# A change to a kernel

A Trainium2 kernel in Tile. Each change is traced through the code before it is run; then its result is given, and at the end why.

## The inputs

From the reference program:

~~~python
D_MODEL = 1024
BATCH = 1
SEQ = 256
DEPTH = 2
N_MEM = 256
EPS = 1e-6
ROPE_THETA = 10000.0
Q_BLOCK = 128
HY_CH = D_MODEL // 2
HY_ORDER = 2
HY_EMB = 33
HY_BANDS = (HY_EMB - 1) // 2
HY_FFN = 64
HY_FAST_PCT = 0.3
HY_SLOW_PCT = 1.5
HY_TARGET = 1e-2
MLA_HEADS = 8
MLA_NOPE = 64
MLA_ROPE = 32
MLA_V = 64
MLA_QK = MLA_NOPE + MLA_ROPE
MLA_Q_RANK = D_MODEL // 4
MLA_KV_RANK = D_MODEL // 8
IN_EVEN = (HY_ORDER + 1) * HY_CH + MLA_Q_RANK + MLA_KV_RANK + MLA_ROPE
MIX_EVEN = HY_CH + MLA_HEADS * MLA_V
DIFF_HEADS = 8
DIFF_HD = D_MODEL // DIFF_HEADS // 2
SUBLN_EPS = 1e-5
X_HEADS = 4
X_HD = D_MODEL // X_HEADS
D_FF = 4 * D_MODEL
N_EVEN = (DEPTH + 1) // 2
N_ODD = DEPTH // 2
kernel_name = "hybrid_hyena_mla_diffattn_encoder"
~~~

The reference program's inputs, by name, type and shape:

~~~text
x: float32 [1, 256, 1024]
mem: float32 [1, 256, 1024]
ev_w_in: float32 [1, 1024, 1952]
ev_conv_w: float32 [1, 3, 1536]
ev_conv_b: float32 [1, 1536]
hy_w1: float32 [1, 33, 64]
hy_b1: float32 [1, 64]
hy_w2: float32 [1, 64, 64]
hy_b2: float32 [1, 64]
hy_w3: float32 [1, 64, 2048]
hy_freq: float32 [1, 64]
hy_skip: float32 [1, 2, 512]
mla_q_norm: float32 [1, 256]
mla_w_uq: float32 [1, 256, 768]
mla_kv_norm: float32 [1, 128]
mla_w_ukv: float32 [1, 128, 1024]
ev_w_out: float32 [1, 1024, 1024]
od_w_qkv: float32 [1, 1024, 3072]
dif_lq1: float32 [1, 64]
dif_lk1: float32 [1, 64]
dif_lq2: float32 [1, 64]
dif_lk2: float32 [1, 64]
dif_subln: float32 [1, 128]
od_w_out: float32 [1, 1024, 1024]
norm_mix: float32 [2, 1024]
norm_cross: float32 [2, 1024]
norm_mlp: float32 [2, 1024]
xa_wq: float32 [2, 1024, 1024]
xa_wkv: float32 [2, 1024, 2048]
xa_wo: float32 [2, 1024, 1024]
mlp_up: float32 [2, 1024, 4096]
mlp_down: float32 [2, 4096, 1024]
mem_norm: float32 [1024]
final_norm: float32 [1024]
~~~

## The kernel

This version passes the check below. Parts that the changes do not touch are left out, as marked.

~~~python
import math
from contextlib import ExitStack
import numpy as np
import concourse.bass as bass
import concourse.tile as tile
from concourse import mybir
from concourse._compat import with_exitstack
F32 = mybir.dt.float32
BF16 = mybir.dt.bfloat16
F32R = mybir.dt.float32r
AF = mybir.ActivationFunctionType
ALU = mybir.AluOpType
AX = mybir.AxisListType
P = 128
D = 1024
EPS = 1e-6
# ... lines 17 to 21 left out
C2 = float(np.float32(TWO_PI - C1))
C3 = float(np.float32(TWO_PI - C1 - C2))
PI_LO = 3.1415925
@with_exitstack
def tile_encoder(ctx: ExitStack, tc: tile.TileContext, a: dict, out: bass.AP):
    nc = tc.nc
    PSUM = bass.MemoryType.PSUM
    count = [0]
    def T(pool, shape, dt, tag, **kw):
        count[0] += 1
        return pool.tile(shape, dt, tag=tag, name=f"{tag}_{count[0]}", **kw)
    def pool(name, stack=ctx, **kw):
        return stack.enter_context(tc.tile_pool(name=name, bufs=1, **kw))
    cst = pool("cst")
    ps = pool("ps", space=PSUM)
    cur = {}
# ... lines 38 to 63 stand in the diff
    def split(hi, lo, src):
        nc.scalar.copy(hi, src)
        nc.vector.tensor_tensor(lo, src, hi.bitcast(F32), op=ALU.subtract)
    def mm3(o, l, r, first, last):
        (lh, ll), (rh, rl) = l, r
        nc.tensor.matmul(o, lh, rh, start=first, stop=False)
# ... lines 70 to 76 stand in the diff
        for t in range(2):
            nc.sync.dma_start(dst[t], xv[t])
    def const(p_, name, shape, src=None):
# ... lines 80 to 145 stand in the diff
        for k in range(nk):
            for t in range(2):
                sl = (slice(None), k0 + k, slice(t * P, (t + 1) * P))
                mm3(banks[t][:, :n], (hh[sl], hl[sl]), (wh[:, k, :], wl[:, k, :]),
                    first and k == 0, last and k == nk - 1)
# ... lines 151 to 160 stand in the diff
                    kk = 4 * i + k
                    mm3(bank[:, c * 256:(c + 1) * 256], (wh[sl], wl[sl]), (hh[:, kk, :], hl[:, kk, :]),
                        kk == 0 and c == 0, kk == 7 and c == 1)
# ... lines 164 to 203 stand in the diff
            nc.vector.scalar_tensor_tensor(y, k, -c, y, op0=ALU.mult, op1=ALU.add)
# ... lines 205 to 301 stand in the diff
    CM, SM = rope[:, :, 0:32], rope[:, :, 32:64]
    for t in range(2):
        ln = t2()
        ssq = col(2)
        nc.scalar.activation(ln[:, :256], lat[t][:, :256], AF.Square, accum_out=ssq[:, 0:1])
        nc.scalar.activation(ln[:, 256:384], lat[t][:, 256:384], AF.Square, accum_out=ssq[:, 1:2])
        rq = rstd_of(ssq[:, 0:1], 1, 256, EPS)
        rk = rstd_of(ssq[:, 1:2], 1, 128, EPS)
        nc.vector.scalar_tensor_tensor(ln[:, :256], lat[t][:, :256], rq, gq[:, :256], op0=ALU.mult, op1=ALU.mult)
        nc.vector.scalar_tensor_tensor(ln[:, 256:384], lat[t][:, 256:384], rk, gq[:, 256:], op0=ALU.mult, op1=ALU.mult)
        kp = T(ep, [P, 96], F32, "kp", bufs=2)
        nc.gpsimd.memset(kp[:, :64], 0.0)
        kr = lat[t][:, 384:416]
        tmp = T(ep, [P, 32], F32, "kptmp", bufs=2)
        nc.vector.tensor_tensor(tmp[:, :16], kr[:, 16:], SM[:, t, :16], op=ALU.mult)
# ... lines 317 to 323 stand in the diff
        sl = (slice(None), slice(0, 3), slice(t * P, (t + 1) * P))
# ... lines 325 to 367 stand in the diff
        cb = CM[:, t, :].unsqueeze(1).to_broadcast([P, 8, 32])
        nc.vector.tensor_tensor(tmp[:, :, :16], qp[:, :, 16:], SM[:, t, :16].unsqueeze(1).to_broadcast([P, 8, 16]), op=ALU.mult)
        nc.vector.tensor_tensor(tmp[:, :, 16:], qp[:, :, :16], SM[:, t, 16:].unsqueeze(1).to_broadcast([P, 8, 16]), op=ALU.mult)
# ... lines 371 to 394 stand in the diff
                nc.tensor.transpose(b[:96, c * 256 + t * P:c * 256 + (t + 1) * P], qsb[t][:, hd * 96:(hd + 1) * 96], ident)
# ... lines 396 to 408 stand in the diff
        r0 = 64 * (hd % 2)
        for m in range(2):
# ... lines 411 to 509 stand in the diff
            ul = T(mp, [P, 4, 256], F32R, "ul", bufs=2)
            for j in range(2):
                b = wk()
                proj_w(h, a["mlp_up"][l, 2 * f + j], b)
                r, sq = t2(), t2()
                nc.scalar.activation(r, b, AF.Relu)
                nc.vector.tensor_tensor(sq, r, r, op=ALU.mult)
# ... lines 517 to 541 stand in the diff
    ls = T(op, [P, 2], F32, "ls")
    nc.vector.reduce_sum(ls, lp, axis=AX.X)
    le = T(op, [P, 2], F32, "le")
    nc.scalar.activation(le, ls, AF.Exp)
    nlam = T(op, [P, 1], F32, "nlam")
# ... lines 547 to 565 stand in the diff
        for t in range(2):
# ... lines 567 to 577 stand in the diff
    def od_head(j, c):
        q, k = qkT[0, j], qkT[1, j]
        av = t2()
        a3 = v3(av, 2)
        es_, rs = [], []
        for m in range(2):
            b = wk()
            r0 = 64 * m
# ... lines 586 to 592 stand in the diff
        nc.vector.tensor_scalar(nr, rs[1], nlam, None, op0=ALU.mult)
        for t in range(2):
            nc.vector.tensor_scalar(es_[0][:, t, :], es_[0][:, t, :], rs[0][:, t:t + 1], None, op0=ALU.mult)
            nc.vector.scalar_tensor_tensor(a3[:, t, :], es_[1][:, t, :], nr[:, t:t + 1], es_[0][:, t, :],
# ... lines 597 to 603 stand in the diff
            for m in range(2):
                nc.tensor.matmul(ob[:, t * P:(t + 1) * P], aT[:, m, t * P:(t + 1) * P], vo[j][:, m, c * P:(c + 1) * P],
                                 start=m == 0, stop=m == 1)
            nc.scalar.activation(on[:, t, :], ob[:, t * P:(t + 1) * P], AF.Square, accum_out=ssq[:, t:t + 1])
        r = rstd_of(ssq, 2, P, SUBLN_EPS)
        for t in range(2):
            nc.vector.tensor_scalar(on[:, t, :], ob[:, t * P:(t + 1) * P], r[:, t:t + 1], None, op0=ALU.mult)
            nc.tensor.transpose(ob[:, 256 + t * P:256 + (t + 1) * P], on[:, t, :], ident)
        hd = 4 * j + c
        nc.scalar.activation(cat[0][:, hd, :], ob[:, 256:], AF.Identity, bias=zero, scale=gsub)
        nc.vector.scalar_tensor_tensor(cat[1][:, hd, :], ob[:, 256:], gsub, cat[0][:, hd, :].bitcast(F32),
# ... lines 615 to 645 stand in the diff
    t = np.linspace(0.0, 1.0, 256, dtype=f)[:, None]
    w = f(2.0 * math.pi / 256) * np.arange(256, dtype=f)[:, None]
    bands = np.linspace(1e-4, 15, 16, dtype=f)[None, :]
    feats = np.concatenate([t, np.cos(bands * w), -np.sin(bands * w)], axis=-1).astype(f)
    deltas = np.linspace(math.log(1e-2) / 1.5, math.log(1e-2) / 0.3, 512, dtype=f)
    win = np.exp(-t * np.abs(deltas)[None, :]).astype(f)
    ropes = []
    for dim in (32, 64):
        inv = f(10000.0) ** (-np.arange(0, dim, 2, dtype=f) / f(dim))
        ang = np.arange(256, dtype=f)[:, None] * inv[None, :].astype(f)
        c, s = np.cos(ang), np.sin(ang)
        ropes += [np.concatenate([c, c], 1), np.concatenate([-s, s], 1)]
    rope = np.concatenate(ropes, 1)[tok].reshape(2, P, 192).transpose(1, 0, 2)
    th = np.pi * (np.arange(128, dtype=np.float64) + 0.5) / 256.0
    e, o = tok[:128].astype(np.float64), tok[128:].astype(np.float64)
# ... lines 661 to 663 left out
    dft = np.stack(mats, axis=1)
    c = {
        "c_ident": np.eye(P),
        "c_feats": feats[tok].T,
        "c_win": win[tok].reshape(2, P, 512).transpose(1, 0, 2),
        "c_rope": rope,
        "c_dft": dft,
    }
    return {k: np.ascontiguousarray(v, dtype=f) for k, v in c.items()}
def _layout(i):
    def cols256(w):
        n = w.shape[-1] // 256
        return w.reshape(2, 4, P, n, 256).transpose(3, 0, 2, 1, 4).reshape(n, 2, P, 1024)
    def cols512(w):
        n = w.shape[-1] // 512
        return w.reshape(4, 2, P, n, 512).transpose(3, 0, 2, 1, 4).reshape(n, 4, P, 1024)
    def rows(w):
        return w.reshape(-1, P, 1024)
# ... lines 682 to 687 stand in the diff
        "mem": i["mem"][0],
        "w_hy": cols256(w_in[:, :1536]),
        "w_lat": w_in[:, 1536:].reshape(4, 2, P, 416).transpose(0, 2, 1, 3).reshape(4, P, 832),
        "conv": conv.reshape(4, 12, P).transpose(2, 0, 1),
        "hy_w1": i["hy_w1"][0],
        "hy_w2": i["hy_w2"][0],
        "hy_w3": i["hy_w3"][0],
        "hy_fb": np.stack([i["hy_b1"][0], i["hy_b2"][0], i["hy_freq"][0]], axis=1),
        "hy_skip": i["hy_skip"],
        "mla_q_norm": i["mla_q_norm"][0],
        "mla_kv_norm": i["mla_kv_norm"][0],
        "w_uq": i["mla_w_uq"][0].reshape(2, P, 768),
        "w_ukv": i["mla_w_ukv"][0],
        "w_out_ev": rows(i["ev_w_out"][0]),
        "od_w_qkv": cols512(i["od_w_qkv"][0]),
# ... lines 703 to 718 stand in the diff
    return {k: np.ascontiguousarray(v) for k, v in d.items()}
def kernel(**inputs):
    import concourse.bacc as _bacc
    from concourse.bass_utils import run_bass_kernel_spmd as _run
    data = _layout({k: np.asarray(v) for k, v in inputs.items()})
    data.update(_constants())
    nc = _bacc.Bacc("TRN2", target_bir_lowering=False, num_devices=1)
    arrays, aps = {}, {}
    for name, arr in data.items():
        arrays[f"in_{name}_dram"] = arr
        aps[name] = nc.dram_tensor(f"in_{name}_dram", arr.shape, mybir.dt.from_np(arr.dtype), kind="ExternalInput").ap()
    o = nc.dram_tensor("out_0_dram", (256, D), F32, kind="ExternalOutput").ap()
    with tile.TileContext(nc) as tc:
# ... lines 732 to 734 left out
~~~

## The check

Each version is built for the chip and then run in the instruction-level simulator with its race detector on. The run must end, and the outputs must be finite and agree with the reference within bounds. A version can fail by a data race, a semaphore race, a deadlock, NaN or inf, wrong values, a read of memory that it has not written, or a refusal by the build. The simulator fills memory that was never written with NaN and refuses most reads of bytes that still belong to an earlier tile. Tile gives a tile its slot at its first write; tiles of one tag take their slots in the order in which the code first writes them, while other ready work may be reordered; a deadlock over slots is found when the kernel is built.

## Change 1, to the kernel above

~~~diff
--- before.py
+++ after.py
@@ -38,26 +38,29 @@
     def phase(stack, raw, w, n8, n4, n2):
         cur.update(wp=pool("wp", stack, reuse_waits="tile"), ring=pool("ring", stack, reuse_waits="tile"),
                    raw=raw, w=w, n8=n8, n4=n4, n2=n2)
-    def acc():
-        return T(ps, [P, 512], F32, "acc", bufs=4)
+    def hb():
+        return T(ps, [P, 512], F32, "h", bufs=4)
     def wk():
-        return T(ps, [P, 512], F32, "wk", bufs=2)
+        return T(ps, [P, 512], F32, "b", bufs=3)
     def fl():
-        return T(ps, [P, 512], F32, "fl", bufs=2)
+        return T(ps, [P, 512], F32, "f", bufs=1)
     def t8(dt=F32):
         return T(cur["ring"], [P, 2048], dt, "t8", bufs=cur["n8"])
     def t4(dt=F32):
         return T(cur["ring"], [P, 1024], dt, "t4", bufs=cur["n4"])
     def t2(n=512):
         return T(cur["ring"], [P, 512], F32, "t2", bufs=cur["n2"])[:, :n]
+    def h2(n=512):
+        return T(ep, [P, 512], F32, "h2", bufs=8)[:, :n]
     def col(n=1):
         return T(cst, [P, n], F32, f"col{n}", bufs=16)
     def v3(t, k):
         return t.rearrange("p (k n) -> p k n", k=k)
-    def weight(src, cols=1024):
-        raw = T(cur["wp"], [P, 1024], F32, "raw", bufs=cur["raw"])[:, :cols]
-        hi = T(cur["wp"], [P, 1024], F32R, "whi", bufs=cur["w"])[:, :cols]
-        lo = T(cur["wp"], [P, 1024], F32R, "wlo", bufs=cur["w"])[:, :cols]
+    def weight(src, cols=1024, side=False):
+        wp_, x, nr, nw = (rp, "f", 1, 2) if side else (cur["wp"], "w", cur["raw"], cur["w"])
+        raw = T(wp_, [P, 1024], F32, x + "raw", bufs=nr)[:, :cols]
+        hi = T(wp_, [P, 1024], F32R, x + "hi", bufs=nw)[:, :cols]
+        lo = T(wp_, [P, 1024], F32R, x + "lo", bufs=nw)[:, :cols]
         nc.sync.dma_start(raw, src)
         split(hi, lo, raw)
         return hi, lo
@@ -70,7 +73,7 @@
         nc.tensor.matmul(o, lh, rl, start=False, stop=False)
         nc.tensor.matmul(o, ll, rh, start=False, stop=last)
     es = ExitStack()
-    phase(es, 4, 4, 2, 4, 10)
+    phase(es, 3, 4, 2, 3, 5)
     ep = pool("ep", es)
     xv = a["x"].rearrange("(m two) d -> two m d", two=2)
     def load_x(dst):
@@ -80,66 +83,56 @@
         t = T(p_, shape, F32, name)
         nc.sync.dma_start(t, a[name] if src is None else src)
         return t
-    def gain(src):
-        g = t4()
-        nc.sync.dma_start(g, src.partition_broadcast(P))
-        return g
+    warm = T(cst, [P, P], F32, "warm")
+    nc.gpsimd.memset(warm, 0.0)
+    wb = wk()
+    for i in range(24):
+        nc.tensor.matmul(wb[:, :P], warm, warm, start=True, stop=True)
     xt = [t4(), t4()]
     load_x(xt)
-    g_mix0 = gain(a["norm_mix"][0])
     ident = const(cst, "c_ident", [P, P])
+    gcol = const(cst, "gcol", [P, 7, 8])
     featsT = const(ep, "c_feats", [33, 256])
     w1 = const(ep, "hy_w1", [33, 64])
     w2 = const(ep, "hy_w2", [64, 64])
     fb = const(ep, "hy_fb", [64, 3])
-    win = v3(t4(), 2)
-    nc.sync.dma_start(win, a["c_win"])
-    w3 = [T(cur["wp"], [P, 1024], F32, "raw", bufs=cur["raw"]) for _ in range(2)]
-    for o in range(2):
-        nc.sync.dma_start(w3[o][:64, :], a["hy_w3"][:, o * 1024:(o + 1) * 1024])
-    dft = const(ep, "c_dft", [P, 10, P])
-    skip = v3(t4(), 2)[0:1]
-    nc.sync.dma_start(skip, a["hy_skip"])
     conv = const(ep, "conv", [P, 4, 12])
-    rope = const(cst, "c_rope", [P, 2, 192])
-    gq = T(ep, [P, 384], F32, "gq")
-    nc.sync.dma_start(gq[:, :256], a["mla_q_norm"].partition_broadcast(P))
-    nc.sync.dma_start(gq[:, 256:], a["mla_kv_norm"].partition_broadcast(P))
-    lamv = const(cst, "dif_l", [P, 4, 64], a["dif_l"].partition_broadcast(P))
-    subln = const(cst, "dif_subln", [P, 1])
-    mhalf = T(cst, [P, 16], F32, "mhalf")
+    mhalf = T(cst, [P, 2], F32, "mhalf")
     nc.gpsimd.memset(mhalf, -0.5)
     zero = T(cst, [P, 1], F32, "zero")
     nc.gpsimd.memset(zero, 0.0)
     junk = T(cst, [P, D], BF16, "junk")
-    CE, SE, CO, SO, NCO, NSO = (dft[:, i, :] for i in range(6))
-    GC = [dft[:, 6, :], dft[:, 8, :]]
-    GS = [dft[:, 7, :], dft[:, 9, :]]
     def rstd_of(ssq, n, dim, eps):
         r = col(n)
         nc.gpsimd.tensor_scalar(r, ssq, 1.0 / dim, eps, op0=ALU.mult, op1=ALU.add)
         r2 = col(n)
         nc.gpsimd.tensor_tensor(r2, r, mhalf[:, :n], op=ALU.pow)
         return r2
-    def norm_t(src, g, dst=None):
-        xn = t4() if dst is None else dst
-        ssq = col()
-        nc.scalar.activation(junk, src, AF.Square, accum_out=ssq)
-        r = rstd_of(ssq, 1, D, EPS)
-        nc.vector.scalar_tensor_tensor(xn, src, r, g, op0=ALU.mult, op1=ALU.mult)
-        return xn
-    def tr_split(xn, hi, lo, t, nk=8):
-        for j in range(0, nk, 4):
+    def tr_split(x, gi, hi, lo, t):
+        for j in range(0, 8, 4):
             b = wk()
             for k in range(4):
-                nc.tensor.transpose(b[:, k * P:(k + 1) * P], xn[:, (j + k) * P:(j + k + 1) * P], ident)
-            sl = (slice(None), slice(j, j + 4), slice(t * P, (t + 1) * P))
-            split(hi[sl], lo[sl], v3(b, 4))
-    def norm_T(g, inplace=False):
+                nc.tensor.transpose(b[:, k * P:(k + 1) * P], x[:, (j + k) * P:(j + k + 1) * P], ident)
+            for k in range(4):
+                sl = (slice(None), j + k, slice(t * P, (t + 1) * P))
+                g = gcol[:, gi, j + k:j + k + 1]
+                src = b[:, k * P:(k + 1) * P]
+                nc.scalar.activation(hi[sl], src, AF.Identity, bias=zero, scale=g)
+                nc.vector.scalar_tensor_tensor(lo[sl], src, g, hi[sl].bitcast(F32), op0=ALU.mult, op1=ALU.subtract)
+    def normed(x, gi, hi, lo, t):
+        ssq = col()
+        nc.scalar.activation(junk, x, AF.Square, accum_out=ssq)
+        r = rstd_of(ssq, 1, D, EPS)
+        nc.vector.tensor_scalar(x, x, r, None, op0=ALU.mult)
+        tr_split(x, gi, hi, lo, t)
+    def gained_T(gi):
         hi, lo = v3(t8(F32R), 8), v3(t8(F32R), 8)
         for t in range(2):
-            tr_split(norm_t(xt[t], g, xt[t] if inplace else None), hi, lo, t)
-        return hi, lo
+            tr_split(xt[t], gi, hi, lo, t)
+        ssq = col(2)
+        for t in range(2):
+            nc.scalar.activation(junk, xt[t], AF.Square, accum_out=ssq[:, t:t + 1])
+        return (hi, lo), ssq
     def proj_x(h, half, k0, nk, n, banks, first, last):
         hh, hl = h
         wh, wl = (v3(z[:, :nk * n], nk) for z in half)
@@ -151,10 +144,10 @@
     def proj_xs(h, src, n, banks):
         for q in range(4):
             proj_x(h, weight(src[q], 2 * n), 2 * q, 2, n, banks, q == 0, q == 3)
-    def proj_w(h, src, bank):
+    def proj_w(h, src, bank, side=False):
         hh, hl = h
         for i in range(2):
-            wh, wl = (v3(z, 4) for z in weight(src[i]))
+            wh, wl = (v3(z, 4) for z in weight(src[i], side=side))
             for c in range(2):
                 for k in range(4):
                     sl = (slice(None), k, slice(c * P, (c + 1) * P))
@@ -164,40 +157,47 @@
     def proj_down(h, hks, src, wks, banks, first, last, by_t=False):
         ws = [weight(src[k]) for k in wks]
         n = len(wks)
-        order = [(i, t) for t in range(2) for i in range(n)] if by_t else [(i, t) for i in range(n) for t in range(2)]
-        for i, t in order:
+        if by_t:
+            order = [(i, t, c) for t in range(2) for c in range(2) for i in range(n)]
+        else:
+            order = [(i, t, c) for i in range(n) for t in range(2) for c in range(2)]
+        for i, t, c in order:
             wh, wl = ws[i]
             sl = (slice(None), hks[i], slice(t * P, (t + 1) * P))
-            for c in range(2):
-                cs = slice(c * 512, (c + 1) * 512)
-                mm3(banks[t][c], (h[0][sl], h[1][sl]), (wh[:, cs], wl[:, cs]), first and i == 0, last and i == n - 1)
-    def residual(banks):
+            cs = slice(c * 512, (c + 1) * 512)
+            mm3(banks[t][c], (h[0][sl], h[1][sl]), (wh[:, cs], wl[:, cs]), first and i == 0, last and i == n - 1)
+    def residual(banks, scale=None):
         for t in range(2):
             for n in range(2):
                 s = xt[t][:, n * 512:(n + 1) * 512]
-                nc.vector.tensor_tensor(s, banks[t][n], s, op=ALU.add)
+                if scale is None:
+                    nc.vector.tensor_tensor(s, banks[t][n], s, op=ALU.add)
+                else:
+                    nc.vector.scalar_tensor_tensor(s, banks[t][n], scale[:, t:t + 1], s, op0=ALU.mult, op1=ALU.add)
     memT = [v3(T(cst, [P, 2048], F32R, f"memT{i}"), 8) for i in range(2)]
-    kTm = T(cst, [P, 8, 256], F32, "kTm")
-    vm = T(cst, [P, 2, D], F32, "vm")
-    def kv_units(l):
-        def ku(u):
-            b = fl()
-            proj_w(memT, a["xa_wk"][l, u], b)
-            nc.scalar.copy(kTm[:, 2 * u:2 * u + 2, :], v3(b, 2))
-        def vu(u):
-            banks = [fl(), fl()]
-            proj_xs(memT, a["xa_wv"][l, u], 512, banks)
-            for t in range(2):
-                nc.scalar.copy(vm[:, t, u * 512:(u + 1) * 512], banks[t])
-        return [lambda u=u: ku(u) for u in range(4)] + [lambda u=u: vu(u) for u in range(2)]
-    units = []
-    def fill(n):
-        for _ in range(min(n, len(units))):
-            units.pop(0)()
+    def mem_k(l, u):
+        b = fl()
+        proj_w(memT, a["xa_wk"][l, u], b, side=True)
+        k = T(rp, [P, 2, 256], F32, "kTm", bufs=3)
+        nc.scalar.copy(k, v3(b, 2))
+        return k
+    def mem_v(l, u):
+        b = fl()
+        for i in range(2):
+            wh, wl = (v3(z, 4) for z in weight(a["xa_wv"][l, u, i], side=True))
+            for k in range(4):
+                kk = 4 * i + k
+                for t in range(2):
+                    sl = (slice(None), kk, slice(t * P, (t + 1) * P))
+                    mm3(b[:, t * 256:(t + 1) * 256], (memT[0][sl], memT[1][sl]), (wh[:, k, :], wl[:, k, :]),
+                        kk == 0 and t == 0, kk == 7 and t == 1)
+        v = T(rp, [P, 2, 256], F32, "vm", bufs=3)
+        nc.scalar.copy(v, v3(b, 2))
+        return v
     def sin_of(b, bias, dst):
-        y = t2(256)[:64]
+        y = h2(256)[:64]
         nc.vector.tensor_scalar(y, b, bias, fb[:, 2:3], op0=ALU.add, op1=ALU.mult)
-        k = t2(256)[:64]
+        k = h2(256)[:64]
         nc.vector.tensor_scalar(k, y, 1.0 / TWO_PI, MAGIC, op0=ALU.mult, op1=ALU.add)
         nc.vector.tensor_scalar(k, k, MAGIC, None, op0=ALU.subtract)
         for c in (C1, C2, C3):
@@ -205,97 +205,152 @@
         nc.vector.tensor_scalar(y, y, PI_LO, -PI_LO, op0=ALU.min, op1=ALU.max)
         nc.scalar.activation(dst, y, AF.Sin)
     KF = []
-    def filters():
-        aT = v3(t2(), 2)[:64]
-        b = fl()
+    aT = T(ep, [64, 2, 256], F32, "aT")
+    def filter_features():
+        b = hb()
         nc.tensor.matmul(b[:64, :256], w1, featsT, start=True, stop=True)
         sin_of(b[:64, :256], fb[:, 0:1], aT[:, 0, :])
-        b = fl()
+        b = hb()
         nc.tensor.matmul(b[:64, :256], w2, aT[:, 0, :], start=True, stop=True)
         sin_of(b[:64, :256], fb[:, 1:2], aT[:, 1, :])
-        for o in range(2):
-            sd = []
-            for j in range(2):
-                hw = []
-                for d in range(2):
-                    b = fl()
-                    nc.tensor.matmul(b, aT[:, 1, j * P:(j + 1) * P], w3[o][:64, d * 512:(d + 1) * 512],
-                                     start=True, stop=True)
-                    w = t2()
-                    nc.vector.tensor_tensor(w, b, win[:, j, :], op=ALU.mult)
-                    hw.append(w)
-                if j == 0:
-                    nc.vector.memset(hw[1][0:1, :], 0.0)
-                s, d = t2(), t2()
-                nc.vector.tensor_tensor(s, hw[0], hw[1], op=ALU.add)
-                nc.vector.tensor_tensor(d, hw[0], hw[1], op=ALU.subtract)
-                if j == 0:
-                    nc.vector.tensor_tensor(s[0:1, :], s[0:1, :], skip[:, o, :], op=ALU.add)
-                sd.append((s, d))
-            ks = []
-            for i, (me, mo) in enumerate(((CE, CO), (SE, SO), (CE, NCO), (SE, NSO))):
-                b = acc()
-                nc.tensor.matmul(b, me, sd[0][i % 2], start=True, stop=False)
-                nc.tensor.matmul(b, mo, sd[1][i % 2], start=False, stop=True)
-                k = T(ep, [P, 512], F32, f"kf{o}{i}")
-                nc.scalar.copy(k, b)
-                ks.append(k)
-            KF.append(ks)
+    def filters(o):
+        w3 = t4()[:64]
+        nc.sync.dma_start(w3, a["hy_w3"][:, o * 1024:(o + 1) * 1024])
+        sd = []
+        for j in range(2):
+            hw = []
+            for d in range(2):
+                b = hb()
+                nc.tensor.matmul(b, aT[:, 1, j * P:(j + 1) * P], w3[:, d * 512:(d + 1) * 512], start=True, stop=True)
+                w = h2()
+                nc.vector.tensor_tensor(w, b, win[:, j, :], op=ALU.mult)
+                hw.append(w)
+            if j == 0:
+                nc.vector.memset(hw[1][0:1, :], 0.0)
+            d = h2()
+            nc.vector.tensor_tensor(d, hw[0], hw[1], op=ALU.subtract)
+            s = hw[0]
+            nc.vector.tensor_tensor(s, s, hw[1], op=ALU.add)
+            if j == 0:
+                nc.vector.tensor_tensor(s[0:1, :], s[0:1, :], skip[o], op=ALU.add)
+            sd.append((s, d))
+        ks = []
+        for i, (me, mo) in enumerate(((CE, CO), (SE, SO), (CE, NCO), (SE, NSO))):
+            b = hb()
+            nc.tensor.matmul(b, me, sd[0][i % 2], start=True, stop=False)
+            nc.tensor.matmul(b, mo, sd[1][i % 2], start=False, stop=True)
+            k = T(ep, [P, 512], F32, f"kf{o}{i}")
+            nc.scalar.copy(k, b)
+            ks.append(k)
+        KF.append(ks)
     def spectrum(o, z):
         kuc, kus, kvc, kvs = KF[o]
-        f = []
-        for me, mo in ((CE, CO), (SE, SO), (CE, NCO), (SE, NSO)):
-            b = acc()
-            nc.tensor.matmul(b, me, z[0], start=True, stop=False)
-            nc.tensor.matmul(b, mo, z[1], start=False, stop=True)
-            f.append(b)
-        def prod(c, s, kc, ks):
+        pq = []
+        for mo, kc, ks in (((CO, SO), kuc, kus), ((NCO, NSO), kvc, kvs)):
+            f = []
+            for i in range(2):
+                b = hb()
+                nc.tensor.matmul(b, (CE, SE)[i], z[0], start=True, stop=False)
+                nc.tensor.matmul(b, mo[i], z[1], start=False, stop=True)
+                f.append(b)
             m = []
-            for x, y in ((c, kc), (s, ks), (c, ks), (s, kc)):
-                r = t2()
+            for x, y in ((f[0], kc), (f[1], ks), (f[0], ks), (f[1], kc)):
+                r = h2()
                 nc.vector.tensor_tensor(r, x, y, op=ALU.mult)
                 m.append(r)
             nc.vector.tensor_tensor(m[0], m[0], m[1], op=ALU.subtract)
             nc.vector.tensor_tensor(m[2], m[2], m[3], op=ALU.add)
-            return m[0], m[2]
-        pc, qs = prod(f[0], f[1], kuc, kus), prod(f[2], f[3], kvc, kvs)
-        ys = []
-        for op in (ALU.add, ALU.subtract):
-            y = []
-            for p_, q_ in zip(pc, qs):
-                r = t2()
-                nc.vector.tensor_tensor(r, p_, q_, op=op)
-                y.append(r)
-            ys.append(y)
-        return ys
-    def softmax_e(sc, nmap, w=256):
-        s3 = sc.rearrange("p (m k) -> p m k", k=w)
-        nm = col(nmap)
+            pq.append(m)
+        (pc, ec, ps_, es_), (qc, _, qs, _) = pq
+        nc.vector.tensor_tensor(ec, pc, qc, op=ALU.add)
+        nc.vector.tensor_tensor(es_, ps_, qs, op=ALU.add)
+        nc.vector.tensor_tensor(pc, pc, qc, op=ALU.subtract)
+        nc.vector.tensor_tensor(ps_, ps_, qs, op=ALU.subtract)
+        return (ec, es_), (pc, ps_)
+    def softmax_e(sc, scale=None):
+        s3 = v3(sc, 2)
+        nm = col(2)
         nc.vector.reduce_max(nm, s3, axis=AX.X, negate=True)
-        e = t2()
-        e3 = e.rearrange("p (m k) -> p m k", k=w)
-        su = col(nmap)
-        for m in range(nmap):
-            nc.scalar.activation(e3[:, m, :], s3[:, m, :], AF.Exp, bias=nm[:, m:m + 1], accum_out=su[:, m:m + 1])
-        r = col(nmap)
+        if scale is not None:
+            nc.vector.tensor_tensor(nm, nm, scale, op=ALU.mult)
+        e3 = v3(t2(), 2)
+        su = col(2)
+        for m in range(2):
+            nc.scalar.activation(e3[:, m, :], s3[:, m, :], AF.Exp, bias=nm[:, m:m + 1],
+                                 scale=1.0 if scale is None else scale[:, m:m + 1], accum_out=su[:, m:m + 1])
+        r = col(2)
         nc.vector.reciprocal(r, su)
         return e3, r
+    def softmax(sc, scale=None):
+        e3, r = softmax_e(sc, scale)
+        for t in range(2):
+            nc.vector.tensor_scalar(e3[:, t, :], e3[:, t, :], r[:, t:t + 1], None, op0=ALU.mult)
+        return e3
     def transposed(p3, dst):
-        b = fl()
-        b3 = v3(b, 2)
+        b3 = v3(wk(), 2)
         for t in range(2):
             for m in range(2):
                 nc.tensor.transpose(b3[:, m, t * P:(t + 1) * P], p3[:, t, m * P:(m + 1) * P], ident)
         nc.scalar.copy(dst, b3)
-    h = norm_T(g_mix0, True)
-    filters()
-    g_mem = gain(a["mem_norm"])
+    h = v3(t8(F32R), 8), v3(t8(F32R), 8)
     for t in range(2):
-        m = t4()
-        nc.sync.dma_start(m, a["mem"][t * P:(t + 1) * P, :])
-        tr_split(norm_t(m, g_mem, m), memT[0], memT[1], t)
-    units += kv_units(0)
-    lat = [acc(), acc()]
+        normed(xt[t], 0, h[0], h[1], t)
+    filter_features()
+    hyS = {}
+    def hy_chunk(u):
+        if u % 2 == 0:
+            hyS[u // 2] = T(ep, [P, 4, 256], F32, "hy", bufs=3)
+        b = wk()
+        proj_w(h, a["w_hy"][u], b)
+        for c in range(2):
+            ct = 2 * u + c
+            src = b[:, c * 256:(c + 1) * 256]
+            y = hyS[ct // 4][:, ct % 4, :]
+            w = [conv[:, j, ct:ct + 1] for j in range(4)]
+            nc.scalar.activation(y, src, AF.Identity, bias=w[3], scale=w[1])
+            e, o, ye, yo = src[:, :P], src[:, P:], y[:, :P], y[:, P:]
+            for dst, s, wt in ((ye, o, w[2]), (yo, e, w[0]), (ye[:, 1:], o[:, :P - 1], w[0]), (yo[:, :P - 1], e[:, 1:], w[2])):
+                nc.vector.scalar_tensor_tensor(dst, s, wt, dst, op0=ALU.mult, op1=ALU.add)
+    def tok_major(y):
+        r = []
+        for t in range(2):
+            b = hb()
+            for c in range(4):
+                nc.tensor.transpose(b[:, c * P:(c + 1) * P], y[:, c, t * P:(t + 1) * P], ident)
+            z = T(ep, [P, 512], F32, "z", bufs=4)
+            nc.scalar.copy(z, b)
+            r.append(z)
+        return r
+    hy_chunk(0)
+    hy_chunk(1)
+    win = v3(t4(), 2)
+    nc.sync.dma_start(win, a["c_win"])
+    dft = const(ep, "c_dft", [P, 10, P])
+    CE, SE, CO, SO, NCO, NSO = (dft[:, i, :] for i in range(6))
+    GC = [dft[:, 6, :], dft[:, 8, :]]
+    GS = [dft[:, 7, :], dft[:, 9, :]]
+    skip = [h2()[0:1] for _ in range(2)]
+    for o in range(2):
+        nc.sync.dma_start(skip[o], a["hy_skip"][:, o, :])
+    filters(0)
+    filters(1)
+    z0 = tok_major(hyS[0])
+    hy_chunk(2)
+    hy_chunk(3)
+    x1 = tok_major(hyS[1])
+    ys = spectrum(0, z0)
+    z1 = []
+    for t in range(2):
+        b = hb()
+        nc.tensor.matmul(b, GC[t], ys[t][0], start=True, stop=False)
+        nc.tensor.matmul(b, GS[t], ys[t][1], start=False, stop=True)
+        nc.vector.tensor_tensor(x1[t], b, x1[t], op=ALU.mult)
+        z1.append(x1[t])
+    rope = const(cst, "c_rope", [P, 2, 192])
+    gq = T(ep, [P, 384], F32, "gq")
+    nc.sync.dma_start(gq[:, :256], a["mla_q_norm"].partition_broadcast(P))
+    nc.sync.dma_start(gq[:, 256:], a["mla_kv_norm"].partition_broadcast(P))
+    lat = [wk(), wk()]
     proj_xs(h, a["w_lat"], 416, lat)
     latT = [T(ep, [P, 3, 256], F32R, f"latT{i}") for i in range(2)]
     kT = T(ep, [P, 8, 256], F32, "q8", bufs=2)
@@ -317,7 +372,7 @@
         nc.vector.tensor_tensor(tmp[:, 16:], kr[:, :16], SM[:, t, 16:], op=ALU.mult)
         nc.vector.tensor_tensor(kp[:, 64:], kr, CM[:, t, :], op=ALU.mult)
         nc.vector.tensor_tensor(kp[:, 64:], kp[:, 64:], tmp, op=ALU.add)
-        b = fl()
+        b = wk()
         for k in range(3):
             nc.tensor.transpose(b[:, k * P:(k + 1) * P], ln[:, k * P:(k + 1) * P], ident)
         nc.tensor.transpose(b[:96, 384:], kp, ident)
@@ -325,43 +380,16 @@
         split(latT[0][sl], latT[1][sl], v3(b[:, :384], 3))
         nc.scalar.copy(kT[64:96, :, t * P:(t + 1) * P],
                        b[64:96, 384:].unsqueeze(1).to_broadcast([32, 8, P]))
-    hyS = {}
-    def hy_chunk(u):
-        if u % 2 == 0:
-            hyS[u // 2] = v3(t4(), 4) if u < 4 else T(ep, [P, 4, 256], F32, "hy2")
-        b = wk()
-        proj_w(h, a["w_hy"][u], b)
-        for c in range(2):
-            ct = 2 * u + c
-            src = b[:, c * 256:(c + 1) * 256]
-            y = hyS[ct // 4][:, ct % 4, :]
-            w = [conv[:, j, ct:ct + 1] for j in range(4)]
-            nc.scalar.activation(y, src, AF.Identity, bias=w[3], scale=w[1])
-            e, o, ye, yo = src[:, :P], src[:, P:], y[:, :P], y[:, P:]
-            for dst, s, wt in ((ye, o, w[2]), (yo, e, w[0]), (ye[:, 1:], o[:, :P - 1], w[0]), (yo[:, :P - 1], e[:, 1:], w[2])):
-                nc.vector.scalar_tensor_tensor(dst, s, wt, dst, op0=ALU.mult, op1=ALU.add)
-    def tok_major(y, dst):
-        r = []
-        for t in range(2):
-            b = fl()
-            for c in range(4):
-                nc.tensor.transpose(b[:, c * P:(c + 1) * P], y[:, c, t * P:(t + 1) * P], ident)
-            z = dst[:, t, :]
-            nc.scalar.copy(z, b)
-            r.append(z)
-        return r
-    qsb = [t4()[:, :768] for t in range(2)]
-    banks = [[acc(), acc()] for t in range(2)]
-    for i in range(2):
-        half = weight(a["w_uq"][i], 768)
-        for t in range(2):
-            sl = (slice(None), i, slice(t * P, (t + 1) * P))
-            for n, (c0, c1) in enumerate(((0, 384), (384, 768))):
-                mm3(banks[t][n][:, :384], (latT[0][sl], latT[1][sl]), (half[0][:, c0:c1], half[1][:, c0:c1]),
-                    i == 0, i == 1)
+    qsb = [T(ep, [P, 768], F32, "qsb", bufs=2) for t in range(2)]
+    wq_ = [weight(a["w_uq"][i], 768) for i in range(2)]
     for t in range(2):
         for n in range(2):
-            nc.scalar.mul(qsb[t][:, n * 384:(n + 1) * 384], banks[t][n][:, :384], 96 ** -0.5)
+            b = wk()
+            cs = slice(n * 384, (n + 1) * 384)
+            for i in range(2):
+                sl = (slice(None), i, slice(t * P, (t + 1) * P))
+                mm3(b[:, :384], (latT[0][sl], latT[1][sl]), (wq_[i][0][:, cs], wq_[i][1][:, cs]), i == 0, i == 1)
+            nc.scalar.mul(qsb[t][:, cs], b[:, :384], 96 ** -0.5)
         q3 = qsb[t].rearrange("p (h d) -> p h d", d=96)
         qp = q3[:, :, 64:96]
         tmp = t2(256).rearrange("p (h d) -> p h d", d=32)
@@ -371,24 +399,22 @@
         nc.vector.tensor_tensor(qp, qp, cb, op=ALU.mult)
         nc.vector.tensor_tensor(qp, qp, tmp, op=ALU.add)
     vl = [T(ep, [P, 512], F32, f"vl{t}") for t in range(2)]
-    half = weight(a["w_ukv"])
-    wh, wl = half
-    if True:
-        for u in range(4):
-            b = fl()
-            for c in range(2):
-                sl = (slice(None), slice((2 * u + c) * P, (2 * u + c) * P + 64))
-                mm3(b[:64, c * 256:(c + 1) * 256], (wh[sl], wl[sl]), (latT[0][:, 2, :], latT[1][:, 2, :]), True, True)
-            nc.scalar.copy(kT[:64, 2 * u:2 * u + 2, :], v3(b[:64, :], 2))
-        for t in range(2):
-            b = fl()
-            sl = (slice(None), 2, slice(t * P, (t + 1) * P))
-            wv = [z.rearrange("p (h d) -> p h d", d=P)[:, :, 64:] for z in half]
-            mm3(b, (latT[0][sl], latT[1][sl]), wv, True, True)
-            nc.scalar.copy(vl[t], b)
+    wh, wl = weight(a["w_ukv"])
+    for u in range(4):
+        b = wk()
+        for c in range(2):
+            sl = (slice(None), slice((2 * u + c) * P, (2 * u + c) * P + 64))
+            mm3(b[:64, c * 256:(c + 1) * 256], (wh[sl], wl[sl]), (latT[0][:, 2, :], latT[1][:, 2, :]), True, True)
+        nc.scalar.copy(kT[:64, 2 * u:2 * u + 2, :], v3(b[:64, :], 2))
+    for t in range(2):
+        b = wk()
+        sl = (slice(None), 2, slice(t * P, (t + 1) * P))
+        wv = [z.rearrange("p (h d) -> p h d", d=P)[:, :, 64:] for z in (wh, wl)]
+        mm3(b, (latT[0][sl], latT[1][sl]), wv, True, True)
+        nc.scalar.copy(vl[t], b)
     qT = T(ep, [P, 8, 256], F32, "q8", bufs=2)
     for u in range(4):
-        b = fl()
+        b = wk()
         for c in range(2):
             for t in range(2):
                 hd = 2 * u + c
@@ -396,13 +422,10 @@
         nc.scalar.copy(qT[:96, 2 * u:2 * u + 2, :], v3(b[:96, :], 2))
     catm = [T(ep, [P, 4, 256], F32R, f"catm{i}") for i in range(2)]
     def mla_scores(hd):
-        b = fl()
+        b = wk()
         for t in range(2):
             nc.tensor.matmul(b[:, t * 256:(t + 1) * 256], qT[:96, hd, t * P:(t + 1) * P], kT[:96, hd, :], start=True, stop=True)
-        e3, r = softmax_e(b, 2)
-        for t in range(2):
-            nc.vector.tensor_scalar(e3[:, t, :], e3[:, t, :], r[:, t:t + 1], None, op0=ALU.mult)
-        return e3
+        return softmax(b)
     def mla_out(hd, e3, ob):
         pT = v3(t2(), 2)
         transposed(e3, pT)
@@ -411,99 +434,92 @@
             nc.tensor.matmul(ob[r0:r0 + 64, :256], vl[m][:, hd * 64:(hd + 1) * 64], pT[:, m, :], start=m == 0, stop=m == 1)
     def mla_pair(u):
         es_ = [mla_scores(2 * u + c) for c in range(2)]
-        ob = fl()
+        ob = wk()
         for c in range(2):
             mla_out(2 * u + c, es_[c], ob)
         split(catm[0][:, u, :], catm[1][:, u, :], ob[:, :256])
+    ys = spectrum(1, z1)
     for u in range(4):
-        hy_chunk(u)
         mla_pair(u)
-    zx = [T(ep, [P, 4, 512], F32, "q8", bufs=2) for _ in range(2)]
-    z0 = tok_major(hyS[0], zx[0][:, 0:2, :])
-    x1 = tok_major(hyS[1], zx[0][:, 2:4, :])
-    ys = spectrum(0, z0)
-    z1 = []
+        if u < 2:
+            hy_chunk(4 + u)
     for t in range(2):
-        b = wk()
-        nc.tensor.matmul(b, GC[t], ys[t][0], start=True, stop=False)
-        nc.tensor.matmul(b, GS[t], ys[t][1], start=False, stop=True)
-        z = zx[1][:, t, :]
-        nc.vector.tensor_tensor(z, b, x1[t], op=ALU.mult)
-        z1.append(z)
-    hy_chunk(4)
-    hy_chunk(5)
-    fill(2)
-    ys = spectrum(1, z1)
-    fill(4)
+        m = t4()
+        nc.sync.dma_start(m, a["mem"][t * P:(t + 1) * P, :])
+        normed(m, 6, memT[0], memT[1], t)
     cat = [v3(t8(F32R), 8) for _ in range(2)]
     for u in range(2):
-        b = wk()
+        b = hb()
         b4 = b.rearrange("p (c t n) -> p c t n", c=2, t=2)
         for c in range(2):
             cs = slice((2 * u + c) * P, (2 * u + c + 1) * P)
             for t in range(2):
                 nc.tensor.matmul(b4[:, c, t, :], ys[t][0][:, cs], GC[t], start=True, stop=False)
                 nc.tensor.matmul(b4[:, c, t, :], ys[t][1][:, cs], GS[t], start=False, stop=True)
-        z = v3(t2(), 2)
+        z = v3(h2(), 2)
         nc.vector.tensor_tensor(z, v3(b, 2), hyS[2][:, 2 * u:2 * u + 2, :], op=ALU.mult)
         split(cat[0][:, 2 * u:2 * u + 2, :], cat[1][:, 2 * u:2 * u + 2, :], z)
-    banks = [[acc(), acc()] for t in range(2)]
+    banks = [[hb(), hb()] for t in range(2)]
     proj_down(catm, (0, 1, 2, 3), a["w_out_ev"], (4, 5, 6, 7), banks, True, False)
     proj_down(cat, (0, 1), a["w_out_ev"], (0, 1), banks, False, False)
     proj_down(cat, (2, 3), a["w_out_ev"], (2, 3), banks, False, True, by_t=True)
     es.close()
-    phase(ctx, 6, 5, 4, 4, 12)
+    phase(ctx, 4, 6, 4, 1, 12)
     rp = pool("rp", reuse_waits="tile")
     xt = [T(rp, [P, D], F32, f"x{t}") for t in range(2)]
     load_x(xt)
     residual(banks)
-    def cross(l, g):
-        h = norm_T(g)
-        fill(2)
+    def cross(l):
+        h, ssq = gained_T(2 + l)
+        rs = rstd_of(ssq, 2, D, EPS)
+        sc = col(2)
+        nc.vector.tensor_scalar(sc, rs, 256 ** -0.5, None, op0=ALU.mult)
         cat = (v3(t8(F32R), 8), v3(t8(F32R), 8))
         e3s = {}
         def front(hd):
-            b = wk()
+            b = hb()
             proj_w(h, a["xa_wq"][l, hd], b)
             qT = v3(t2(), 2)
-            nc.scalar.mul(qT, v3(b, 2), 256 ** -0.5)
+            nc.scalar.copy(qT, v3(b, 2))
+            kT = mem_k(l, hd)
             s = wk()
             for t in range(2):
                 for c in range(2):
-                    nc.tensor.matmul(s[:, t * 256:(t + 1) * 256], qT[:, c, t * P:(t + 1) * P], kTm[:, 2 * hd + c, :],
+                    nc.tensor.matmul(s[:, t * 256:(t + 1) * 256], qT[:, c, t * P:(t + 1) * P], kT[:, c, :],
                                      start=c == 0, stop=c == 1)
-            e3, r = softmax_e(s, 2)
-            for t in range(2):
-                nc.vector.tensor_scalar(e3[:, t, :], e3[:, t, :], r[:, t:t + 1], None, op0=ALU.mult)
-            e3s[hd] = e3
+            e3s[hd] = softmax(s, sc)
         def back(hd):
+            v = mem_v(l, hd)
             pT = v3(t2(), 2)
             transposed(e3s.pop(hd), pT)
-            ob = fl()
+            ob = hb()
             for c in range(2):
                 for m in range(2):
-                    nc.tensor.matmul(ob[:, c * 256:(c + 1) * 256], vm[:, m, (2 * hd + c) * P:(2 * hd + c + 1) * P],
+                    nc.tensor.matmul(ob[:, c * 256:(c + 1) * 256], v[:, m, c * P:(c + 1) * P],
                                      pT[:, m, :], start=m == 0, stop=m == 1)
             split(cat[0][:, 2 * hd:2 * hd + 2, :], cat[1][:, 2 * hd:2 * hd + 2, :], v3(ob, 2))
-        banks = [[acc(), acc()] for t in range(2)]
-        def wo(hd):
-            ks = (2 * hd, 2 * hd + 1)
-            proj_down(cat, ks, a["xa_wo"][l], ks, banks, hd == 0, hd == 3, by_t=hd == 3)
         front(0)
         for hd in range(1, 4):
             front(hd)
             back(hd - 1)
+        banks = [[hb(), hb()] for t in range(2)]
+        def wo(hd):
+            ks = (2 * hd, 2 * hd + 1)
+            proj_down(cat, ks, a["xa_wo"][l], ks, banks, hd == 0, hd == 3, by_t=hd == 3)
         wo(0)
+        wo(1)
         back(3)
-        for hd in range(1, 4):
-            wo(hd)
+        wo(2)
+        wo(3)
         residual(banks)
-    def mlp(l, g):
-        h = norm_T(g)
-        fill(2)
+    def mlp(l):
+        h, ssq = gained_T(4 + l)
+        r2 = col(2)
+        nc.vector.tensor_scalar(r2, ssq, 1.0 / D, EPS, op0=ALU.mult, op1=ALU.add)
+        nc.vector.reciprocal(r2, r2)
         ms = ExitStack()
         mp = pool("mp", ms, reuse_waits="tile")
-        banks = [[acc(), acc()] for t in range(2)]
+        banks = [[hb(), hb()] for t in range(2)]
         NB = 8
         def up(f):
             uh = T(mp, [P, 4, 256], F32R, "uh", bufs=2)
@@ -517,25 +533,23 @@
                 split(uh[:, 2 * j:2 * j + 2, :], ul[:, 2 * j:2 * j + 2, :], v3(sq, 2))
             return uh, ul
         def down(f, u):
-            for i in range(2):
-                ks = (2 * i, 2 * i + 1)
-                proj_down(u, ks, a["mlp_down"][l], [4 * f + k for k in ks], banks, f == 0 and i == 0,
-                          f == NB - 1 and i == 1, by_t=f == NB - 1 and i == 1)
+            end = f == NB - 1
+            for ks in ([(0, 1, 2, 3)] if end else [(0, 1), (2, 3)]):
+                proj_down(u, ks, a["mlp_down"][l], [4 * f + k for k in ks], banks, f == 0 and ks[0] == 0, end, by_t=end)
         prev = up(0)
         for f in range(1, NB):
             u = up(f)
             down(f - 1, prev)
             prev = u
         down(NB - 1, prev)
-        residual(banks)
+        residual(banks, r2)
         ms.close()
-    cross(0, gain(a["norm_cross"][0]))
-    units += kv_units(1)
-    g = gain(a["norm_mlp"][0])
-    mlp(0, g)
-    g = gain(a["norm_mix"][1])
+    cross(0)
+    mlp(0)
     os_ = ExitStack()
     op = pool("op", os_, reuse_waits="tile")
+    lamv = const(op, "dif_l", [P, 4, 64], a["dif_l"].partition_broadcast(P))
+    subln = const(op, "dif_subln", [P, 1])
     lp = T(op, [P, 2, 64], F32, "lp")
     lv = lamv.rearrange("p (a b) d -> p a b d", b=2)
     nc.vector.tensor_tensor(lp, lv[:, :, 0, :], lv[:, :, 1, :], op=ALU.mult)
@@ -547,19 +561,18 @@
     nc.vector.tensor_scalar(nlam, le[:, 1:2], le[:, 0:1], LAM_INIT, op0=ALU.subtract, op1=ALU.subtract)
     gsub = T(op, [P, 1], F32, "gsub")
     nc.vector.tensor_scalar(gsub, subln, 1.0 - LAM_INIT, None, op0=ALU.mult)
-    h = norm_T(g)
-    fill(2)
+    h, ssq = gained_T(1)
+    rs = rstd_of(ssq, 2, D, EPS)
     cat = (v3(t8(F32R), 8), v3(t8(F32R), 8))
     CD, SD = rope[:, :, 64:128], rope[:, :, 128:192]
-    banks_o = [[acc(), acc()] for t in range(2)]
     vo = [T(op, [P, 2, 512], F32, f"vo{j}") for j in range(2)]
     qkT = {}
     def qkv(j, part):
-        banks = [wk(), wk()]
+        banks = [hb(), hb()]
         proj_xs(h, a["od_w_qkv"][2 * part + j], 512, banks)
         if part == 2:
             for t in range(2):
-                nc.scalar.copy(vo[j][:, t, :], banks[t])
+                nc.scalar.activation(vo[j][:, t, :], banks[t], AF.Identity, bias=zero, scale=rs[:, t:t + 1])
             return
         dT = T(op, [P, 4, 256], F32, f"qkT{part}", bufs=2)
         qkT[part, j] = dT
@@ -567,11 +580,15 @@
             src = banks[t].rearrange("p (h d) -> p h d", d=64)
             r, tmp = t2(), t2()
             r3, m3 = (z.rearrange("p (h d) -> p h d", d=64) for z in (r, tmp))
-            nc.vector.tensor_tensor(m3[:, :, :32], src[:, :, 32:], SD[:, t, :32].unsqueeze(1).to_broadcast([P, 8, 32]), op=ALU.mult)
-            nc.vector.tensor_tensor(m3[:, :, 32:], src[:, :, :32], SD[:, t, 32:].unsqueeze(1).to_broadcast([P, 8, 32]), op=ALU.mult)
-            nc.vector.tensor_tensor(r3, src, CD[:, t, :].unsqueeze(1).to_broadcast([P, 8, 64]), op=ALU.mult)
+            rt = rs[:, t:t + 1]
+            def turned(dst, s_, tab):
+                tab = tab.unsqueeze(1).to_broadcast([P, 8, tab.shape[-1]])
+                nc.vector.scalar_tensor_tensor(dst, s_, rt, tab, op0=ALU.mult, op1=ALU.mult)
+            turned(m3[:, :, :32], src[:, :, 32:], SD[:, t, :32])
+            turned(m3[:, :, 32:], src[:, :, :32], SD[:, t, 32:])
+            turned(r3, src, CD[:, t, :])
             nc.vector.tensor_tensor(r, r, tmp, op=ALU.add)
-            b = fl()
+            b = wk()
             for c in range(4):
                 nc.tensor.transpose(b[:, c * P:(c + 1) * P], r[:, c * P:(c + 1) * P], ident)
             nc.scalar.mul(dT[:, :, t * P:(t + 1) * P], v3(b, 4), 64 ** -0.5 if part == 0 else 1.0)
@@ -586,7 +603,7 @@
             for t in range(2):
                 nc.tensor.matmul(b[:, t * 256:(t + 1) * 256], q[r0:r0 + 64, c, t * P:(t + 1) * P], k[r0:r0 + 64, c, :],
                                  start=True, stop=True)
-            e3, r = softmax_e(b, 2)
+            e3, r = softmax_e(b)
             es_.append(e3)
             rs.append(r)
         nr = col(2)
@@ -597,7 +614,7 @@
                                            op0=ALU.mult, op1=ALU.add)
         aT = v3(t2(), 2)
         transposed(a3, aT)
-        ob = fl()
+        ob = hb()
         ssq = col(2)
         on = v3(t2(256), 2)
         for t in range(2):
@@ -615,31 +632,40 @@
                                        op0=ALU.mult, op1=ALU.subtract)
     def od_out(kc):
         ks = (2 * kc, 2 * kc + 1)
-        proj_down(cat, ks, a["od_w_out"], ks, banks_o, kc == 0, kc == 3, by_t=kc == 3)
+        proj_down(cat, ks, a["od_w_out"], ks, banks_o[0], kc == 0, kc == 3, by_t=kc == 3)
+    banks_o = []
     for part in range(3):
         qkv(0, part)
     for part in range(3):
         qkv(1, part)
         od_head(0, part)
     od_head(0, 3)
-    fill(1)
     od_head(1, 0)
+    od_head(1, 1)
+    banks_o.append([[hb(), hb()] for t in range(2)])
     od_out(0)
-    od_head(1, 1)
+    od_head(1, 2)
     od_out(1)
-    od_head(1, 2)
     od_head(1, 3)
     od_out(2)
     od_out(3)
-    residual(banks_o)
+    residual(banks_o[0])
     os_.close()
-    fill(9)
-    cross(1, gain(a["norm_cross"][1]))
-    mlp(1, gain(a["norm_mlp"][1]))
-    g = gain(a["final_norm"])
+    cross(1)
+    mlp(1)
+    fp = pool("fp", reuse_waits="tile")
+    g = T(fp, [P, D], F32, "gfin")
+    nc.sync.dma_start(g, a["final_norm"].partition_broadcast(P))
     od = out.rearrange("(m two) d -> two m d", two=2)
     for t in range(2):
-        nc.sync.dma_start(od[t], norm_t(xt[t], g))
+        ssq = col()
+        nc.scalar.activation(junk, xt[t], AF.Square, accum_out=ssq)
+        r = rstd_of(ssq, 1, D, EPS)
+        for n in range(2):
+            cs = slice(n * 512, (n + 1) * 512)
+            y = t2()
+            nc.vector.scalar_tensor_tensor(y, xt[t][:, cs], r, g[:, cs], op0=ALU.mult, op1=ALU.mult)
+            nc.sync.dma_start(od[t][:, cs], y)
 def _constants():
     f = np.float32
     tok = np.concatenate([np.arange(0, 256, 2), np.arange(1, 256, 2)])
@@ -682,6 +708,7 @@
     def both(fn, w):
         return np.stack([fn(w[0]), fn(w[1])])
     w_in = i["ev_w_in"][0]
+    gains = np.concatenate([i["norm_mix"], i["norm_cross"], i["norm_mlp"], i["mem_norm"][None]], 0)
     conv = np.concatenate([i["ev_conv_w"][0], i["ev_conv_b"][0][None]], 0)
     d = {
         "x": i["x"][0],
@@ -703,16 +730,13 @@
         "dif_l": np.stack([i["dif_lq1"][0], i["dif_lk1"][0], i["dif_lq2"][0], i["dif_lk2"][0]]),
         "dif_subln": i["dif_subln"][0][:, None],
         "od_w_out": rows(i["od_w_out"][0]),
-        "norm_mix": i["norm_mix"],
-        "norm_cross": i["norm_cross"],
-        "norm_mlp": i["norm_mlp"],
+        "gcol": gains.reshape(7, 8, P).transpose(2, 0, 1),
         "xa_wq": both(cols256, i["xa_wq"]),
         "xa_wk": both(cols256, i["xa_wkv"][:, :, :1024]),
-        "xa_wv": both(cols512, i["xa_wkv"][:, :, 1024:]),
+        "xa_wv": both(cols256, i["xa_wkv"][:, :, 1024:]),
         "xa_wo": both(rows, i["xa_wo"]),
         "mlp_up": both(cols256, i["mlp_up"]),
         "mlp_down": both(rows, i["mlp_down"]),
-        "mem_norm": i["mem_norm"],
         "final_norm": i["final_norm"],
     }
     d["hy_skip"] = d["hy_skip"].reshape(1, 2, 512)
~~~

### Trace

1. The diff, in order.
- PSUM tags: `acc` 4, `wk` 2, `fl` 2 become `h` 4 (`hb`), `b` 3 (`wk`), `f` 1 (`fl`), one bank each.
- New SBUF tag `h2` (8). `weight` gains `side`, with tags `fraw` 1, `fhi` 2, `flo` 2 in `rp`.
- Phase 1 counts become (3, 4, 2, 3, 5). A zero `warm` tile feeds 24 matmuls. Constants move and `mhalf` shrinks to 2 columns.
- Norm: gains come from `gcol`. `gained_T` defers the rstd to `sc`, `r2` and `rs`.
- `proj_down` gets a new loop order and `residual` a scale.
- `mem_k`/`mem_v` make K and V per head. `xa_wv` becomes `cols256`.
- Filters, `spectrum`, softmax, hyena and MLA are reordered. `hy` and `qsb` now stand wholly in `ep`, and `z` gets its own tag there.
- Phase 2 is (4, 6, 4, 1, 12). `cross`, `mlp` and the odd layer are rewritten over `hb`, and the final norm is rewritten too.

2. PSUM size: 4 + 3 + 1 = 8 tiles of `[P, 512]` F32, 2 KiB each. The Trainium skill's PSUM page gives 8 banks of 2 KiB per partition, so the pool is exactly full. No `h` tile can borrow a ninth bank.

3. SBUF in phase 1, bytes per partition. `cst`: warm 512, ident 512, gcol 224, mhalf and zero 64, junk 2048, rope 1536, memT 16384, cols 1024 = 22304. `wp`: 11 x 4096 = 45056. `ring`: 16384 + 12288 + 10240 = 38912. `ep`: h2 16384, feats 1024, w1/w2 512, fb 32, conv 192, aT 2048, kf 16384, hy 12288, z 8192, dft 5120, gq 1536, latT 6144, q8 16384, kp 768, kptmp 256, qsb 6144, vl 4096, catm 8192 = 105696. The total is 211968, against about 208 KiB. It fits.

4. SBUF in phase 2. `cst` 22304; `wp` 16 x 4096 = 65536; `ring` t8 32768 and t2 24576 (`t4` is not called after `es.close()`); `rp` 8192 + 20480 + 6144 + 6144 = 40960. That gives 186144. `op` adds lamv 1024, subln 32, lp 512, four small tiles 128, vo 8192, qkT 16384 = 26272, so 212416. That is a few hundred bytes under the limit. `mp` (16384) and `fp` (4096) are smaller.

5. Do slots rotate? `skip[1]` is an `h2` tile held while `filters(1)` writes its `hw` tiles. The passing `spectrum` wrote 12 `t2` tiles over 10 slots, the eleventh reading the first (`pc`), so strict rotation would have stopped it. Slots come from whatever is free, and peak live counts decide. For `h2` the peak in `filters`, in code order, is 1 skip + 2 + 3 = 6. In `spectrum`, 4 + 4 = 8, since `ec` and `es_` reuse `m[1]` and `m[3]`. Both fit 8.

6. Other phase 1 tags. `t4`: x0, x1, `win`, then two `w3` and two `m`, never more than 3 needed at once. `b`: `lat` holds 2 and the transpose bank is the third, so 3. An MLA pair has `ob` plus one `transposed` bank. `t2`: two `e3` and two `pT`, under 5. `z`: 4 tiles, with `x1[t]` reused in place. `weight` x 4 for `catm` needs 4 hi and 4 lo, which are present.

7. `mem_v` numbers. Start falls only at `kk == 0 and t == 0`, stop at `kk == 7 and t == 1`. By the Trainium skill's PSUM page, the first flag clears the written bits of the whole bank on all four quadrants, so the t = 1 half overwrites on its first matmul and accumulates later. `cols256` gives row i*512 + k*128 + p, matching `kk = 4 * i + k`. `v[:, m, c * P:...]` then covers head columns 256*hd + 128*c.

8. Deferred scale. `nm` is the negated maximum times `sc`, and Exp computes `scale * s + bias`, so the softmax is that of `sc * s` with `sc` positive. For the MLP, relu(r*x) squared is r squared times relu(x) squared, and `r2` is 1/(ssq/D + eps). Both agree with normalising first. `rs` in the odd layer outlives 20 later `col2` tiles, but it occupies one of 16 slots, and a head needs 10 at most.

9. `h` banks in phase 1. `filters`, `tok_major` and `spectrum` hold one or two at a time. The final `banks` take 4 and no `hb` call follows until `residual(banks)` has read them in phase 2. No cycle there.

10. `cross`, the same tag, traced. `front(0)`: `b = hb()` is released by `nc.scalar.copy(qT, ...)`. Trips hd = 1, 2, 3 each use one front bank and one `ob = hb()`, released by `split`. After hd = 3, `back(2)` is done and all 4 slots can become free.

11. Then `banks = [[hb(), hb()] for t in range(2)]`. `wo(0)` calls `proj_down(... hd == 0, hd == 3 ...)`, whose order for i = 0 is (t, c) = (0,0), (0,1), (1,0), (1,1). All four banks are first written there, taking slots 1 to 4 of `h`. `wo(1)` only accumulates.

12. `back(3)` follows. `ob = hb()` is first written by `nc.tensor.matmul(ob[:, c * 256:...], v[...], pT...)`. It is the fifth live `h` tile. Question: can one of the four be released earlier? Their only reader is `residual(banks)`, and `wo(2)` and `wo(3)` still write them. No release can precede `wo(3)`.

13. Does `wo(3)` need `back(3)`? It calls `proj_down(cat, (6, 7), ...)`, reading `cat[0][:, 6, :]` and `[:, 7, :]`. Those are written by `split(cat[0][:, 2 * hd:2 * hd + 2, :], ..., v3(ob, 2))` with hd = 3. So `ob` waits for a bank, the bank waits for `residual` behind `wo(3)`, and `wo(3)` waits for `ob`. The cycle closes.

14. Could reordering escape by writing `ob` before the banks? First writes of one tag keep code order, and the code writes all four banks in `wo(0)` before `back(3)`. So `ob` cannot overtake. Before the change `back` used `fl()`, a separate tag with 2 slots, and the cycle did not exist.

15. The odd layer repeats it. `banks_o.append([[hb(), hb()] ...])`, `od_out(0)` fills all four, then `od_head(1, 2)` asks for `ob = hb()`, while `residual(banks_o[0])` needs `od_out(3)`, which needs `cat` from heads 6 and 7. The MLP has no such request: `up` uses `wk()` beside its four banks.

16. Remaining places. `side` weights need `rp`, first used in `cross(0)` after `rp` exists. `mem_k` reads `memT`, written by the two `normed(m, 6, ...)` calls. The final norm writes `y` from `t2` and stores both halves.

17. Weighing: space fits narrowly and the arithmetic holds. The fifth `h` tile in `cross(0)` is met on every schedule and depends on no timing, so the build's slot allocation should find it before any simulation. The forecast is a deadlock over the slots of tag `h`.

Verdict before the run: it deadlocks (chance of passing: 3 in 100).

### Result

The version deadlocked.

~~~text
DeadlockException: Deadlock detected!
Tile h_489_2589 (needed by I-2590, InstMatmult from kernel.py::498) is waiting for a slot of tag 'h' of pool 'ps' (bufs=4); all of that tag's slots are held by h_463_2443, h_464_2444, h_465_2445, h_466_2446.
Tile whi_538_2879 (needed by I-2882, InstTensorCopy from kernel.py::68) is waiting for a slot of tag 'whi' of pool 'wp' (bufs=6); all of that tag's slots are held by whi_497_2633, whi_500_2639, whi_518_2743, whi_521_2773, whi_527_2810, whi_530_2840.
Tile wraw_554_3011 (needed by I-3014, InstDMACopy from kernel.py::64) is waiting for a slot of tag 'wraw' of pool 'wp' (bufs=4); all of that tag's slots are held by wraw_537_2878, wraw_540_2908, wraw_546_2945, wraw_549_2975.
Tile kTm_1194_6400 (needed by I-6401, InstTensorCopy from kernel.py::182) is waiting for a slot of tag 'kTm' of pool 'rp' (bufs=3); all of that tag's slots are held by kTm_1109_5820, kTm_1130_5962, kTm_1162_6181.
Tile f_1200_6418 (needed by I-6425, InstMatmult from kernel.py::72) is waiting for a slot of tag 'f' of pool 'ps' (bufs=1); all of that tag's slots are held by f_1187_6339.
Tile fraw_1231_6602 (needed by I-6605, InstDMACopy from kernel.py::64) is waiting for a slot of tag 'fraw' of pool 'rp' (bufs=1); all of that tag's slots are held by fraw_1228_6572.
Tile fhi_1229_6573 (needed by I-6576, InstTensorCopy from kernel.py::68) is waiting for a slot of tag 'fhi' of pool 'rp' (bufs=2); all of that tag's slots are held by fhi_1202_6420, fhi_1205_6450.
If the tiles on a line above must be live at the same time, raise bufs= for their tag or give some of them another tag.
  line 755, in kernel: with tile.TileContext(nc) as tc:
~~~

## Trying a fix

Steps 10 to 15 found it: h_489_2589 is `ob` of `back(3)`, a fifth tile against bufs=4, and h_463_2443 to h_466_2446 are the banks that `wo(0)` wrote. The other lines wait behind it. Both `ob` requests, in `back` and in `od_head`, need a tag other than `h`.

~~~diff
--- before.py
+++ after.py
@@ -493,5 +493,5 @@
             pT = v3(t2(), 2)
             transposed(e3s.pop(hd), pT)
-            ob = hb()
+            ob = wk()
             for c in range(2):
                 for m in range(2):
@@ -615,5 +615,5 @@
         aT = v3(t2(), 2)
         transposed(a3, aT)
-        ob = hb()
+        ob = wk()
         ssq = col(2)
         on = v3(t2(256), 2)
~~~

With `ob` on tag `b`, nothing asks for an `h` tile while the four output banks are held. In code order the score and `transposed` banks are read out before `ob` is first written, and `ob` is read before the next `wk()`, so three slots suffice. PSUM stays at eight banks. What remains is anything the deadlock hid, such as the few hundred bytes of SBUF slack in the odd layer or an ordering fault, and these weigh less than the closed cycle. Chance of passing: 84 in 100.

The patched version passed the check.

The run confirms the cure under the check; the patched version was not run on a chip. Both edits ran together, so neither is proven alone. "The other lines wait behind it" is likely rather than shown, as the message prints no link between its lines. The patch cures the fault. `ob` now shares the three `b` banks. A change of tag is not the only way. Another, not run, keeps `ob` on `h` and moves `wo(0)` and `wo(1)` after `back(3)`, and `od_out(0)` and `od_out(1)` after `od_head(1, 3)`. Moving only the `hb()` calls of the four banks would not help, since a tile takes its slot at its first write.

## Why change 1 failed

A tile waits while all slots of its tag are held, as the message says. The section on the check adds that first writes of one tag keep code order. Before the change, `ob` came from `fl()` and the output banks from `acc()`, so a full set of output banks could not keep `ob` from a slot.

On a chip. The build stops while the instructions are being ordered, so no program exists and nothing reaches a chip.

The trace in hindsight. The forecast was right. Steps 11 to 13 decided it, and step 15 rightly named the second place. Step 6 overstates one need: the `catm` call of `proj_down` runs with `i` outermost, so each weight can be released after its own matmuls, and four `hi` and four `lo` slots are enough but likely not required. The SBUF sums recount to 211968 and 212416 bytes against about 208 KiB. The message does not name the cycle in step 15, and it was not run on its own; the patched version no longer has it. The patched version leaves every allocation size unchanged, so its pass also settles the doubts on space and the `h2` count.

To carry over. When PSUM tags are merged, count the live tiles of the merged tag from the first write of long-held accumulation banks to their last read. Include every temporary bank whose result those accumulations still need.
